# A change to a kernel

A Trainium2 kernel in raw Bass. Each change is traced through the code before it is run; then its result is given, and at the end why.

## The inputs

From the reference program:

~~~python
D_MODEL = 1024
BATCH = 1
SEQ = 256
DEPTH = 1
D_MIX = D_MODEL
CONV_WIDTH = D_MIX // 2
CONV_GROUPS = 8
CONV_K = 3
GLA_WIDTH = D_MIX - CONV_WIDTH
GLA_HEADS = 4
GLA_DV = GLA_WIDTH // GLA_HEADS
GLA_DK = GLA_DV // 2
GLA_RANK = 16
GLA_NORMALIZER = 16.0
GLA_CHUNK = 64
N_EXPERTS = 32
TOP_K = 4
D_FF = D_MODEL
SWIGLU_LIMIT = 7.0
SWIGLU_ALPHA = 1.702
MOE_BLOCK = 256
RMS_EPS = 1e-5
D_IN = 3 * CONV_WIDTH + 2 * GLA_HEADS * GLA_DK + 2 * GLA_WIDTH + GLA_RANK
kernel_name = "hybrid_conv_gla_moe_block"
_drawn_inputs = setup_inputs
def setup_inputs(seed: int = 0) -> dict:
    key = jax.random.key(seed)
    ks = jax.random.split(key, 17)
    f32 = jnp.float32
    def nrm(k, shape, scale):
        return jax.random.normal(k, shape, f32) * scale
    return {
        "x": nrm(ks[0], (BATCH, SEQ, D_MODEL), 1.0),
        "norm_mix_g": 1.0 + nrm(ks[1], (DEPTH, D_MODEL), 0.02),
        "w_in": nrm(ks[2], (DEPTH, D_MODEL, D_IN), D_MODEL ** -0.5),
        "conv_w": nrm(ks[3], (DEPTH, CONV_K, CONV_WIDTH), CONV_K ** -0.5),
        "w_gk_up": nrm(ks[4], (DEPTH, GLA_RANK, GLA_HEADS * GLA_DK), GLA_RANK ** -0.5),
        "b_gk_up": nrm(ks[5], (DEPTH, GLA_HEADS * GLA_DK), 0.1),
        "gla_norm_g": 1.0 + nrm(ks[6], (DEPTH, GLA_DV), 0.02),
        "w_out": nrm(ks[7], (DEPTH, D_MIX, D_MODEL), D_MIX ** -0.5),
        "norm_ffn_g": 1.0 + nrm(ks[8], (DEPTH, D_MODEL), 0.02),
        "w_router": nrm(ks[9], (DEPTH, D_MODEL, N_EXPERTS), D_MODEL ** -0.5),
        "b_router": nrm(ks[10], (DEPTH, N_EXPERTS), 0.01),
        "w_gate_up": nrm(ks[11], (DEPTH, N_EXPERTS, D_MODEL, 2 * D_FF), D_MODEL ** -0.5),
        "b_gate_up": nrm(ks[12], (DEPTH, N_EXPERTS, 2 * D_FF), 0.02),
        "w_down": nrm(ks[13], (DEPTH, N_EXPERTS, D_FF, D_MODEL), D_FF ** -0.5),
        "b_down": nrm(ks[14], (DEPTH, N_EXPERTS, D_MODEL), 0.02),
        "norm_final_g": 1.0 + nrm(ks[15], (D_MODEL,), 0.02),
    }
def setup_inputs(seed=0):
    import zlib
    import numpy as np
    out = dict(_drawn_inputs(seed))
    spreads = {}
    factors = {'gla_norm_g': 3.248,
     'b_router': 2.917,
     'b_gate_up': 6.225,
     'b_down': 7.204,
     'norm_final_g': 2.868}
    for name, (base, spread) in spreads.items():
        noise = np.random.default_rng([zlib.crc32(name.encode()), seed]).standard_normal(out[name].shape)
        drawn = base * np.exp(spread * noise) if base else spread * noise
        out[name] = jnp.asarray(drawn.astype(out[name].dtype))
    for name, factor in factors.items():
        out[name] = (out[name] * factor).astype(out[name].dtype)
    return out
~~~

## The kernel

This version passes the check below. Parts that the changes do not touch are left out, as marked.

~~~python
import numpy as np
import concourse.bass as bass
from concourse import mybir
from contextlib import ExitStack
P = 128
D = 1024
T = 256
TT = T // P
KT = D // P
CONV = 512
CT = CONV // P
TAPS = 3
HEADS = 4
DK = 64
DV = 128
PAIRS = HEADS // 2
CH = 64
NCH = T // CH
RANK = 16
QUAD = 32
# ... lines 21 to 33 left out
COL_BGK, COL_GLA, COL_CONV, COL_FFN = 0, 2, 3, 3 + TAPS * CT
NCOLS = COL_FFN + KT
FIRST_KS = ((0, 1), (1, 2), (2, 4), (4, KT))
GPAD = 64
CHUNK = 4096
SLOT_BYTES = 4 * CHUNK
RING = 12
BIG = 3.0e38
# ... lines 42 to 47 stand in the diff
ORDER = (FREE, 2, 3, 4, 5, 6, 7, 8, 9, 0, 1, 10)
IN_PARTS = {10: 2, 12: 4, 13: 2, 14: 2, 15: 2, 16: 2, 17: 2}
QUARTER = 256
BY_K = CHUNK // KT
# ... lines 52 to 60 left out
def mix_slot(m):
    return m % MIX_SLOTS
# ... lines 63 to 66 left out
LOAD_ORDER = load_order()
# ... lines 68 to 77 left out
        self.first, self.odd = first, odd
# ... lines 79 to 90 left out
    for g, (it, j) in enumerate(LOAD_ORDER):
# ... lines 92 to 106 left out
def build(nc, x, x_cols, cols_in, w_qk, w_in, w_gk_down, w_gk_up, w_out, w_router, b_router, w_expert, b_gate_up, w_down_last, b_down, norm_final_g, out):
# ... lines 108 to 117 left out
    with ctx:
        def sem(name):
            return ctx.enter_context(nc.semaphore(name))
        def at(name, shape, offset, dt=f32):
            return nc.alloc_sbuf_tensor_at(name, shape, dt, offset=LOW + offset)
        def row(names, offset, limit):
            made = []
            for name, shape, dt in names:
                made.append(at(name, shape, offset, dt))
                offset += -(-4 * int(np.prod(shape[1:])) // 32) * 32
            assert offset <= limit, (names[0][0], offset, limit)
            return made
        def slot_at(i):
            return KEPT + ORDER.index(i) * SLOT_BYTES
# ... lines 132 to 136 left out
        y_t = at("y_t", [P, KT, T], 8192)
# ... lines 138 to 160 left out
        table_f = at("table_f", [1, 2 * TABLE], table_at)
        br_bc, lg, left, ex = row((
            ("br_bc", [P, E], f32), ("lg", [P, TT, E], f32), ("left", [P, TT, E], f32),
            ("ex", [P, TT, E], f32)), 18432, 20480)
        gk, la, lb, e_neg, e_rem, k_rem, reset, wgk, gkl = row((
            ("gk", [P, PAIRS, T], f32), ("la", [P, PAIRS, T], f32), ("lb", [P, PAIRS, T], f32),
# ... lines 167 to 178 stand in the diff
        g_t, sil, conv, u_t = row((
            ("g_t", [P, HEADS, T], f32), ("sil", [P, HEADS, T], f32), ("conv", [P, CT, T], f32),
            ("u_t", [P, CT, T], f32)), slot_at(9), slot_end(9))
        junk = at("junk", [P, D], slot_at(9))
        diag = at("diag", [P, TT, P], slot_at(9) + 2 * 4096)
        g_h, u_pad, wr, wr_g, bc, parts_sb, ident4 = row((
# ... lines 185 to 188 left out
        h_t = g_h[:, GPAD:GPAD + KT * T].rearrange("p (k t) -> p k t", k=KT)
# ... lines 190 to 201 left out
        bank = [ctx.enter_context(nc.psum_tensor(f"bank{i}", [P, 512], f32)) for i in range(4)]
# ... lines 203 to 209 left out
        s_small = sem("small_loaded")
# ... lines 211 to 213 left out
        s_slot = [sem(f"slot{i}_loaded") for i in range(RING)]
# ... lines 215 to 218 left out
        s_v0 = sem("v_weights_first_half_loaded")
# ... lines 220 to 232 left out
        s_pj = sem("projected")
        s_pk = sem("v_kept")
        s_pkd = sem("projection_scaled")
# ... lines 236 to 241 stand in the diff
        s_cs = sem("log_sums_ready")
        s_ex = sem("decays_ready")
        s_dec = sem("decayed_ready")
        s_kt = sem("k_transposed")
        s_krow = sem("k_row_ready")
        s_kv = sem("kv_ready")
        s_st = sem("state_ready")
        s_sc = sem("scores_ready")
        s_sck = sem("scores_kept")
        s_mask = sem("scores_masked")
        s_o = sem("o_ready")
# ... lines 253 to 261 stand in the diff
        s_partk = sem("partial_logits_kept")
        s_id4 = sem("stacked_identity_ready")
        s_lg = sem("logits_ready")
# ... lines 265 to 311 left out
        s_fin = sem("out_ready_dve")
        s_fin1 = sem("out_ready_act")
        s_slot1x = sem("slot_table_ready")
# ... lines 315 to 328 stand in the diff
        @block.sync
        def _(sp):
            for i, (k0, k1) in enumerate(FIRST_KS):
                c = slice(GPAD + k0 * T if i else 0, GPAD + k1 * T)
                src = x_cols[P * c.start:P * c.stop].rearrange("(p n) -> p n", p=P)
                sp.dma_start(g_h[:, c], src).then_inc(s_xc[i], 16)
            sp.dma_start(wgk[:, :, :], w_gk_down.rearrange("p (k r) -> p k r", k=KT)).then_inc(s_small, 16)
            sp.dma_start(wgu[:, :, :], w_gk_up.rearrange("r (a p) -> r a p", p=P)).then_inc(s_small, 16)
            for t in range(TT):
                sp.dma_start(xs[:, t, :], x_v[:, t, :]).then_inc(s_x[t], 16)
            for c in range(1, MIX_CHUNKS):
                if c == MIX_SLOTS:
                    sp.dma_start(ring[FREE][:, :], w_expert[0, 0][:, 0:CHUNK]).then_inc(s_slot[FREE], 16)
                if c >= MIX_SLOTS:
                    sp.wait_ge(s_pj, PROJ.index((c - MIX_SLOTS, 1)) + 1)
                src = w_in[c - 1] if c < WO else w_out[c - WO]
                if c == VV:
                    h = slice(0, CHUNK // 2)
                    sp.dma_start(ring[mix_slot(VV)][:, h], src[:, h]).then_inc(s_v0, 16)
                    h = slice(CHUNK // 2, CHUNK)
                    sp.dma_start(ring[mix_slot(VV)][:, h], src[:, h]).then_inc(s_slot[mix_slot(VV)], 16)
                    continue
                sp.dma_start(ring[mix_slot(c)][:, :], src).then_inc(s_slot[mix_slot(c)], 16)
            def load(it, j, e, c=slice(0, CHUNK)):
                at_c = slice(j % 2 * CHUNK + c.start, j % 2 * CHUNK + c.stop)
                if isinstance(e, int):
                    src = w_expert[e, j // 2][:, at_c]
                else:
                    src = w_expert[ds(e, 1), j // 2, :, at_c].rearrange("e p n -> p (e n)")
                sp.dma_start(ring[expert_slot(it, j)][:, c], src).then_inc(s_slot[expert_slot(it, j)], 16)
            def load_loop():
                with sp.Fori(LOOP_FROM, LOOP_TO, 2) as first:
                    for odd in range(2):
                        for i in range(ITEM_CHUNKS // 2):
                            sp.wait_ge(s_used, first * ITEM_CHUNKS + (odd * ITEM_CHUNKS + 2 * i + 1 - RING + 1))
# ... lines 364 to 381 stand in the diff
                        sp.wait_ge(s_ygla, 2)
                    elif g == 7:
# ... lines 384 to 390 stand in the diff
                        sp.wait_ge(s_op, 4)
                    elif g == 11:
                        sp.wait_ge(s_lg, 2)
                    elif g not in IN_PARTS:
                        sp.wait_ge(s_used, g - RING + 1)
                    if g in IN_PARTS:
                        parts = IN_PARTS[g]
# ... lines 398 to 408 left out
                    elif (it, j) in PIECES:
                        ends = PIECES[it, j]
                        for p in range(len(ends) - 1):
                            c = slice(ends[p], ends[p + 1])
                            at_c = slice(j % 2 * CHUNK + ends[p], j % 2 * CHUNK + ends[p + 1])
                            src = w_down_last[j - 4][:, c] if (it, j // 4) == (E - 1, 1) else w_expert[it, j // 2][:, at_c]
                            sp.dma_start(ring[expert_slot(it, j)][:, c], src).then_inc(s_piece[it, j][p], 16)
# ... lines 416 to 440 left out
            def link(ins):
                steps[0] += 1
                ins.then_inc(s_pool, 1)
                pool.wait_ge(s_pool, steps[0])
# ... lines 445 to 485 left out
        def _(act_e):
            act_e.preload_act_table_set("natural_log_exp_and_others")
            for i, (k0, k1) in enumerate(FIRST_KS):
                c = slice(k0 * HALF, k1 * HALF)
                src = w_qk[P * c.start:P * c.stop].rearrange("(p n) -> p n", p=P)
                act_e.dma_start(ring[mix_slot(QK)][:, c], src).then_inc(s_qk[i], 16)
            act_e.dma_start(cols[:, :], cols_in).then_inc(s_cols, 16)
# ... lines 493 to 496 left out
            def rsqrt(t, total, plus):
                roots[0] += 1
                c = slice(t, t + 1)
                act_e.activation(lnv[:, c], total, ACT.Ln, scale=1.0 / D, bias=plus).then_inc(s_lv, 1)
                act_e.wait_ge(s_lv, roots[0])
                act_e.activation(root[:, c], lnv[:, c], ACT.Exp, scale=-0.5).then_inc(s_rs, 1)
# ... lines 503 to 515 left out
            def keep_v(n):
                i = PROJ[n][1]
                act_e.wait_ge(s_pj, n + 1)
                act_e.activation(v_row[:, i, :], bank[n % 4][:, :], ACT.Copy, scale=rstd[:, i:i + 1]).then_inc(s_pk, 1)
            act_e.wait_ge(s_gkb, 1)
            act_e.activation(la[:, :, :], gk[:, :, :], ACT.Abs).then_inc(s_sp, 1)
            act_e.wait_ge(s_sp, 1)
            act_e.activation(lb[:, :, :], la[:, :, :], ACT.Exp, scale=-1.0).then_inc(s_sp, 1)
            act_e.wait_ge(s_sp, 2)
            act_e.activation(la[:, :, :], lb[:, :, :], ACT.Ln, bias=one_c[:, 0:1]).then_inc(s_ln, 1)
            keep_v(3)
            act_e.wait_ge(s_cs, 1)
            act_e.activation(e_pos[:, :, :], lb[:, :, :], ACT.Exp, scale=1.0 / NORMALIZER).then_inc(s_ex, 1)
# ... lines 529 to 540 stand in the diff
                act_e.activation(o, bank[5 + i][:, :].rearrange("p (a t) -> p a t", a=2), ACT.Ln,
# ... lines 542 to 547 stand in the diff
                act_e.copy(h_t[:, k0:k1, t * P:(t + 1) * P],
                           dst_bank[:, c0:c0 + (k1 - k0) * P].rearrange("p (a t) -> p a t", t=P)).then_inc(s_trA, 1)
            def square_part(i, c0, c1, junk):
                act_e.wait_ge(s_x2, 2 + i + 1)
# ... lines 552 to 559 left out
            act_e.copy(parts_sb[:, :], bank[4][:, P:2 * P]).then_inc(s_partk, 1)
# ... lines 561 to 569 left out
            act_e.activation(ex[:, :, :], ex[:, :, :], ACT.Exp).then_inc(s_le, 1)
            for f in range(2):
                act_e.wait_ge(s_xg, 1)
                act_e.copy(x_row[:, f * 256:(f + 1) * 256], bank[3][:, f * 256:(f + 1) * 256]).then_inc((s_xr_a, s_xr)[f], 1)
            act_e.preload_act_table_set("sigmoid_and_others")
            def keep_gathered(it):
                act_e.wait_ge(s_xg, it + 1)
                act_e.copy(x_row[:, :], bank[3][:, :]).then_inc(s_xr, 1)
            def keep_p_t(it):
                act_e.wait_ge(s_pt, it + 1)
                act_e.copy(p_t_of(it)[:, :], bank[3][:, 0:T]).then_inc(s_ptk, 1)
            def keep_gate_up(it, h):
                act_e.wait_ge(s_used, used_after(it, 2 * h + 1))
                act_e.copy(gu_sb[:, h, :], bank[h][:, :]).then_inc(s_guk, 1)
            def sigmoid(it, h):
                act_e.wait_ge(s_gl, it * 2 + (h + 1))
                act_e.activation(act_of(it)[:, 4 * h:4 * h + 4, :], gu_b[:, 0, :, :], ACT.Sigmoid, scale=ALPHA).then_inc(s_sig, 1)
            def keep_z(it):
                act_e.wait_ge(s_dn, it + 1)
                act_e.copy(z[:, :], bank[0][:, :]).then_inc(s_z, 1)
# ... lines 590 to 652 left out
            def scale(t, c0, c1):
                act_e.activation(y_out[:, t, c0:c1], y_out[:, t, c0:c1], ACT.Copy, scale=rstd[:, t:t + 1]).then_inc(s_fin1, 1)
# ... lines 655 to 661 left out
        def _(dve):
            steps = [0]
            def link(ins):
                steps[0] += 1
                ins.then_inc(s_dve, 1)
                dve.wait_ge(s_dve, steps[0])
            made = [0]
            def rstd_of(t, total, plus):
                c = slice(t, t + 1)
                dve.tensor_scalar(var[:, c], total, -0.5 / D, plus, ALU.mult, ALU.add).then_inc(s_rstd, 1)
# ... lines 672 to 676 left out
                dve.scalar_tensor_tensor(out=rstd[:, c], in0=tmp2[:, c], scalar=1.5, in1=root[:, c],
                                         op0=ALU.add, op1=ALU.mult).then_inc(s_rstd, 1)
                dve.wait_ge(s_rstd, made[0] + 3)
                made[0] += 3
            for i, (k0, k1) in enumerate(FIRST_KS):
                dve.wait_ge(s_xc[i], 16)
                for k in range(k0, k1):
                    dve.tensor_scalar(h_t[:, k, :], h_t[:, k, :], g_mix[:, k:k + 1], None, ALU.mult).then_inc(s_h, 1)
# ... lines 685 to 691 left out
            dve.tensor_copy(bc[:, :], bank[7][:, 0:T]).then_inc(s_bck, 1)
            dve.wait_ge(s_bck, 1)
            def twice(row):
                return row[:, :].rearrange("p (a t) -> p a t", a=1).broadcast_to([P, 2, T])
            def keep_scaled(n):
                what, i = PROJ[n]
                dve.wait_ge(s_pj, n + 1)
# ... lines 699 to 711 stand in the diff
            ins.then_inc(s_gkb, 1)
            dve.wait_ge(s_const, 2)
            dve.wait_ge(s_ln, 1)
            link(dve.scalar_tensor_tensor(out=lb[:, :, :], in0=gk[:, :, :], scalar=0.0, in1=la[:, :, :],
                                          op0=ALU.min, op1=ALU.subtract))
# ... lines 717 to 723 left out
            dve.tensor_tensor(gk_c, lb_c[:, :, CH - 1:CH].broadcast_to([P, PAIRS * NCH, CH]), lb_c,
                              ALU.subtract).then_inc(s_cs, 1)
            dve.wait_ge(s_pkd, 3)
            dve.wait_ge(s_ex, 1)
            dve.scalar_tensor_tensor(out=q_dec[:, :, :], in0=qk[:, 0, :, :], scalar=DK ** -0.5, in1=e_pos[:, :, :],
                                     op0=ALU.mult, op1=ALU.mult).then_inc(s_dec, 1)
            dve.wait_ge(s_ex, 2)
# ... lines 731 to 739 stand in the diff
                for c in range(2):
                    r = slice(CH * c, CH * (c + 1))
                    dve.tensor_copy(sc[r, :, b:HEADS:2, r], src[r, :, :, r]).then_inc(s_sck, 1)
            for n in range(NCH - 1):
                dve.wait_ge(s_kv, n + 1)
                kv = bank[(6, 7, 4)[n]][:, :].rearrange("p (a b v) -> p a b v", a=PAIRS, b=2)
                for b in range(2):
# ... lines 747 to 749 left out
                    else:
                        for a in range(PAIRS):
                            last = (n + 1) * CH - 1
                            ins = dve.scalar_tensor_tensor(out=state[r, n, a, b, :], in0=state[r, n - 1, a, b, :],
                                                           scalar=e_pos[r, a, last:last + 1], in1=kv[r, a, b, :],
                                                           op0=ALU.mult, op1=ALU.add)
                ins.then_inc(s_st, 1)
# ... lines 757 to 775 stand in the diff
                        src = u_pad[:, c, j:j + T]
                        if j == 0:
                            ins = dve.tensor_scalar(conv[:, c, :], src, w, None, ALU.mult)
                        else:
# ... lines 780 to 786 stand in the diff
                link(dve.tensor_tensor(o_r[:, r, :], bank[(7, 4)[i]][:, :].rearrange("p (a t) -> p a t", a=2),
# ... lines 788 to 797 stand in the diff
                              ALU.mult).then_inc(s_wr, 1)
            dve.tensor_reduce(ident4[:, :], ident[:, :].rearrange("p (c e) -> p e c", c=SPLITS), AX.X, ALU.add).then_inc(s_id4, 1)
            def add_out(n, t, c0, c1, src):
                dve.wait_ge(s_op, n + 1)
                dve.tensor_tensor(xs[:, t, c0:c1], xs[:, t, c0:c1], src, ALU.add).then_inc(s_x2, 1)
# ... lines 803 to 833 left out
            dve.tensor_copy(h_t[:, 6:8, P:T], bank[6][:, 2 * P:4 * P].rearrange("p (a t) -> p a t", a=2)).then_inc(s_trD, 1)
# ... lines 835 to 845 left out
            dve.tensor_tensor(gates[:, :, :], ex[:, :, :],
                              ngt[:, :].rearrange("p (t a) -> p t a", a=1).broadcast_to([P, TT, E]), ALU.mult).then_inc(s_gtk, 1)
# ... lines 848 to 857 left out
            def keep_turned(it):
                dve.wait_ge(s_xT, it + 1)
                g = cols[:, COL_FFN:COL_FFN + KT].rearrange("p (a f s) -> p a f s", a=2, s=1)
                dve.tensor_tensor(x_t_of(it)[:, :, :].rearrange("p (a f) s -> p a f s", a=2),
                                  bank[3][:, :].rearrange("p (f a s) -> p a f s", f=4, a=2),
                                  g.broadcast_to([P, 2, 4, SLOTS]), ALU.mult).then_inc(s_xt, 1)
# ... lines 864 to 941 left out
            def times_g(h, t, done):
                def part(x):
# ... lines 944 to 976 left out
            def mean_square(t):
                c = slice(t, t + 1)
                dve.wait_ge(s_sq, 3 + t)
                dve.tensor_scalar(var[:, c], ssh[:, 1, c], 1.0 / D, tmp2[:, c], ALU.mult, ALU.add).then_inc(s_tot, 1)
# ... lines 981 to 992 left out
        def _(pe):
            mm = nc.tensor.matmul
            pe.wait_ge(s_ones, 1)
# ... lines 996 to 1045 stand in the diff
                    pe.wait_ge(s_h, k + 1)
                    for m in ms:
                        ins = mm(bank[m // 2][:, m % 2 * T:(m % 2 + 1) * T], w[:, k, m * P:(m + 1) * P], h_t[:, k, :],
                                 start=k == 0 and m % 2 == 0, stop=k == KT - 1, skip_group_check=True)
                return ins
            for i, (k0, k1) in enumerate(FIRST_KS):
                pe.wait_ge(s_qk[i], 16)
                if k1 < KT:
                    project_qk(range(4), range(k0, k1))
# ... lines 1055 to 1080 stand in the diff
                for b in range(2):
                    h = 2 * a + b
                    ins = mm(bank[(6, 7, 4)[n]][DK * b:DK * (b + 1), h * DV:(h + 1) * DV],
                             k_row[r, n // 2, a * P + b * DK:a * P + (b + 1) * DK],
# ... lines 1085 to 1092 left out
            for b in range(2):
                if b == 1:
                    pe.wait_ge(s_st, 1)
                r = slice(DK * b, DK * (b + 1))
                for a in range(PAIRS):
                    for t in range(TT):
                        for c in range(2):
                            c0 = (a * TT + t) * P + c * CH
                            tokens = slice(t * P + c * CH, t * P + (c + 1) * CH)
# ... lines 1102 to 1109 stand in the diff
                    for t in range(TT):
                        h = 2 * a + b
                        c0 = a * T + t * P
                        mm(bank[(7, 4)[b]][:, c0:c0 + P], v_row[:, t, h * DV:(h + 1) * DV], sc[:, t, h, :],
                           start=a == 0 and t == 0, stop=False, skip_group_check=True)
            for a in range(PAIRS):
                for n in range(1, NCH):
                    for b in range(2):
                        r = slice(DK * b, DK * (b + 1))
                        c0 = a * T + n * CH
                        ins = mm(bank[(7, 4)[b]][:, c0:c0 + CH], state[r, n - 1, a, b, :], q_dec[r, a, n * CH:(n + 1) * CH],
# ... lines 1121 to 1134 stand in the diff
                    mm(bank[1][:, 0:P], ones[:, :], before[:, :], start=True, stop=True)
            def out_project(t, n, q, js, last):
                w = ring[mix_slot(WO + n)][:, :].rearrange("p (q k c) -> p q k c", q=2, k=KT)[:, q, :, :]
                if (t, n, q) == (0, 1, 0):
                    pe.wait_ge(s_slot[mix_slot(WO + 1)], 16 * 2)
                ks = list(range(CT, KT)) + list(range(CT))
# ... lines 1141 to 1147 stand in the diff
                             start=j == 0, stop=j == KT - 1)
                if last:
                    ins.then_inc(s_op, 1)
            def transpose_x(t, k0, k1, ready):
# ... lines 1152 to 1169 left out
            def sum_parts():
                pe.wait_ge(s_partk, 1)
                mm(bank[4][:, 0:E], parts_sb[:, :], ident4[:, :], start=True, stop=True).then_inc(s_lg, 1)
# ... lines 1173 to 1199 left out
            mm(bank[5][:, 0:E], before[:, :], chosen[:, 0, :], start=True, stop=True).then_inc(s_rk, 1)
# ... lines 1201 to 1321 left out
            def scatter(it):
                pe.wait_ge(s_z, number(it) + 1)
                first = isinstance(it, int) and it == 0
# ... lines 1325 to 1462 left out
def _lay_out(inputs):
# ... lines 1464 to 1467 left out
    qk = w[:, :, col0[QK]:col0[QK] + 512].reshape(P, CHUNK)
# ... lines 1469 to 1471 left out
    first = [np.concatenate([g_mix, columns[:, 0:FIRST_KS[0][1] * T]], axis=1)]
# ... lines 1473 to 1484 left out
    last = np.asarray(inputs["w_down"])[0, E - 1].reshape(KT, P, 2, 2, QUARTER)
# ... lines 1486 to 1508 left out
~~~

## The check

Each version is built for the chip and then run in the instruction-level simulator with its race detector on. The run must end, and the outputs must be finite and agree with the reference within bounds. A version can fail by a data race, a semaphore race, a deadlock, NaN or inf, wrong values, a read of memory that it has not written, or a refusal by the build. The simulator fills memory that was never written with NaN and refuses most reads of bytes that still belong to an earlier tile. The race detector takes semaphore waits and drains, with what follows from them, as order. Queue order serves between TensorE's matmuls and transposes, except in the row-tile case below; on another engine it does not order a compute instruction's write after an earlier compute instruction's read, whatever the distance. It also counts as data races, when nothing orders them, two engines on one PSUM bank and 32-partition quadrant, reads included; two matmuls from different row tiles of one tiling mode into one bank and quadrant; and two Pool instructions in which different Q7 cores both read or both write the same 16 partitions, the cores being counted from each operand's start partition. A wait on an engine's compute instruction covers its earlier compute instructions. Most reads of SBUF or PSUM bytes last written under another tensor's name are refused, padding included.

## Change 1, to the kernel above

~~~diff
--- before.py
+++ after.py
@@ -42,6 +42,8 @@
 MIX_CHUNKS = 8
 MIX_SLOTS = 6
 QK, VV, GG, UU, CC, BB, WO = range(7)
+BLOCKED = (GG, UU, CC, BB)
+PRODUCTS, SUMS, PARTS, QUADS = 7, 4, 4, 4
 ITEM_CHUNKS = 6
 HALF = 512
 FREE = 11
@@ -167,12 +169,15 @@
             ("e_neg", [P, PAIRS, T], f32), ("e_rem", [P, PAIRS, T], f32), ("k_rem", [P, PAIRS, T], f32),
             ("reset", [P, PAIRS * NCH, CH], f32), ("wgk", [P, KT, QUAD], f32), ("gkl", [P, T], f32)),
             slot_at(6), slot_end(6))
-        qk, k_dec, q_dec, e_pos, k_row, wgu, bc2 = row((
+        qk, k_dec, q_dec, e_pos, k_row, wgu = row((
             ("qk", [P, 2, PAIRS, T], f32), ("k_dec", [P, PAIRS, 2, T], f32), ("q_dec", [P, PAIRS, T], f32),
-            ("e_pos", [P, PAIRS, T], f32), ("k_row", [P, TT, PAIRS * P], f32), ("wgu", [P, PAIRS, P], f32), ("bc2", [P, T], f32)),
+            ("e_pos", [P, PAIRS, T], f32), ("k_row", [P, TT, PAIRS * P], f32), ("wgu", [P, PAIRS, P], f32)),
             slot_at(7), slot_end(7))
         o_r = qk[:, :, :, :].rearrange("p a b t -> p (a b) t")
         o_sq = k_dec[:, :, :, :].rearrange("p a b t -> p (a b) t")
+        h_sums = at("h_sums", [P, 4, 4, P], slot_at(6))
+        parts_of = at("parts_of", [P, PARTS, 2, P], slot_at(6) + 8192)
+        w_sum = at("w_sum", [P, 4, 2 * P], slot_at(6) + 12288)
         v_row, state, sc = row((
             ("v_row", [P, TT, HEADS * DV], f32), ("state", [P, NCH - 1, PAIRS, 2, DV], f32),
             ("sc", [P, TT, HEADS, P], f32)), slot_at(8), slot_end(8))
@@ -236,6 +241,12 @@
         s_diag = sem("rstd_diagonal_ready")
         s_bc = sem("rstd_spread")
         s_bck = sem("rstd_spread_kept")
+        s_prod = sem("block_product_ready")
+        s_sum = sem("weight_sum_ready")
+        s_hs = sem("h_half_scaled")
+        s_ts = sem("h_sum_ready")
+        s_part = sem("block_product_kept")
+        s_quad = sem("quadrant_ready")
         s_gk = sem("gk_ready")
         s_gkb = sem("gk_biased")
         s_ln = sem("softplus_ready")
@@ -253,9 +264,9 @@
         s_osq = sem("o_squared")
         s_ms = sem("o_mean_ready")
         s_or = sem("o_rsqrt_ready")
-        s_sg = sem("silu_exp_ready")
+        s_sg = sem("sigmoid_of_g_ready")
+        s_sil = sem("silu_ready")
         s_ygla = sem("y_gla_ready")
-        s_yconv = sem("y_conv_ready")
         s_op = sem("out_projected")
         s_x2 = sem("x2_ready")
         s_parts = sem("partial_logits_ready")
@@ -315,14 +326,22 @@
         s_out = sem("out_stored")
         s_dve = sem("dve_step")
         s_pool = sem("pool_step")
-        PROJ = [(QK, 0), (QK, 1), ("gk", 0), (VV, 0), (VV, 1), (GG, 0), (GG, 1),
-                (UU, 0), (UU, 1), (CC, 0), (CC, 1), (BB, 0), (BB, 1)]
+        PROJ = [(QK, 0), (QK, 1), ("gk", 0), (VV, 0), (VV, 1)]
+        BLOCK_BANKS = ((1, 2), (3, 0), (1, 2), (3, 0))
         OUT_BANK = (5, 6, 1, 2, 7)
         TURN_BANK = ((0, 3), (0, 6))
         def two_tiles(n):
             return bank[n % 4][:, :].rearrange("p (a t) -> p a t", a=2)
         def chunk_view(c, k):
             return ring[mix_slot(c)][:, :].rearrange("p (k n) -> p k n", k=k)
+        def w_block(c, m, half):
+            return chunk_view(BLOCKED[c], KT)[:, 4 * half:4 * half + 4, 2 * P * m:2 * P * (m + 1)]
+        def h_block(half, t):
+            return h_t[:, 4 * half:4 * half + 4, t * P:(t + 1) * P]
+        def quad_of(x, m, t):
+            return x[:, 2 * m:2 * m + 2, t * P:(t + 1) * P]
+        def region(c, b, r):
+            return bank[BLOCK_BANKS[c][b]][:, r * 2 * P:(r + 1) * 2 * P]
         def weights(it, j):
             return ring[expert_slot(it, j)][:, :].rearrange("p (k a n) -> p k a n", k=4, a=2)
         block = ctx.enter_context(nc.Block())
@@ -364,18 +383,17 @@
                             sp.dma_start(ring_pair[odd * ITEM_CHUNKS // 2 + i][:, :],
                                          w_expert[ds(first + odd, 1), i].rearrange("e p n -> p (e n)")).then_inc(
                                              s_slot[signal_slot(InLoop(first, odd), 2 * i)], 16)
-            for g, (it, j) in enumerate(LOAD_ORDER):
+            for g in [0, 1, 2, 7, 3, 4, 5, 6] + list(range(8, len(LOAD_ORDER))):
+                it, j = LOAD_ORDER[g]
                 if it in PAIRED:
                     if g == LOOP_FROM * ITEM_CHUNKS:
                         load_loop()
                     continue
                 if g > 0:
                     if g < 5:
-                        sp.wait_ge(s_pj, PROJ.index((g + 1, 1)) + 1)
+                        sp.wait_ge(s_prod, PRODUCTS * g)
                     elif g == 5:
-                        sp.wait_ge(s_dec, 3)
-                        sp.wait_ge(s_ex, 3)
-                        sp.wait_ge(s_kt, 1)
+                        sp.wait_ge(s_quad, QUADS * len(BLOCKED))
                     elif g == 6:
                         sp.wait_ge(s_o, 2)
                         sp.wait_ge(s_ms, 2)
@@ -384,7 +402,7 @@
                         sp.wait_ge(s_o, 2)
                     elif g == 8:
                         sp.wait_ge(s_ygla, 2)
-                        sp.wait_ge(s_yconv, 2)
+                        sp.wait_ge(s_quad, QUADS * len(BLOCKED))
                     elif g == 9:
                         sp.wait_ge(s_op, 3)
                     elif g == 10:
@@ -529,12 +547,26 @@
             act_e.activation(e_neg[:, :, :], lb[:, :, :], ACT.Exp, scale=-1.0 / NORMALIZER).then_inc(s_ex, 1)
             act_e.activation(e_rem[:, :, :], gk[:, :, :], ACT.Exp, scale=1.0 / NORMALIZER).then_inc(s_ex, 1)
             keep_v(4)
-            act_e.wait_ge(s_pkd, 5)
-            act_e.activation(sil[:, :, :], g_t[:, :, :], ACT.Exp, scale=-1.0).then_inc(s_sg, 1)
+            def keep_part(c, p, product, src):
+                act_e.wait_ge(s_prod, PRODUCTS * c + product)
+                act_e.copy(parts_of[:, p, :, :], src.rearrange("p (a t) -> p a t", a=2)).then_inc(s_part, 1)
+            def keep_parts(c):
+                act_e.wait_ge(s_quad, QUADS * c)
+                keep_part(c, 0, 1, region(c, 0, 0))
+                keep_part(c, 1, 3, region(c, 1, 0))
+                keep_part(c, 2, 4, region(c, 1, 1))
+                keep_part(c, 3, 5, region(c, 0, 0))
+            keep_parts(0)
+            act_e.preload_act_table_set("sigmoid_and_others")
+            act_e.wait_ge(s_quad, QUADS)
+            act_e.activation(sil[:, :, :], g_t[:, :, :], ACT.Sigmoid).then_inc(s_sg, 1)
+            act_e.preload_act_table_set("natural_log_exp_and_others")
+            keep_parts(1)
             for i in range(2):
                 act_e.wait_ge(s_o, i + 1)
                 act_e.activation(o_sq[:, 2 * i:2 * i + 2, :], bank[(7, 4)[i]][:, :].rearrange("p (a t) -> p a t", a=2),
                                  ACT.Square).then_inc(s_osq, 1)
+            keep_parts(2)
             for i in range(2):
                 act_e.wait_ge(s_ms, i + 1)
                 o = o_r[:, 2 * i:2 * i + 2, :]
@@ -542,6 +574,7 @@
                                  scale=1.0 / DV, bias=eps_c[:, 0:1]).then_inc(s_ol, 1)
                 act_e.wait_ge(s_ol, i + 1)
                 act_e.activation(o, o, ACT.Exp, scale=-0.5).then_inc(s_or, 1)
+            keep_parts(3)
             def keep_x2(n, t, k0, k1, dst_bank):
                 act_e.wait_ge(s_tr, n + 1)
                 c0 = k0 % 4 * P
@@ -699,13 +732,49 @@
                 if what == "gk":
                     dve.tensor_tensor(gkl[:, :], bank[n % 4][:, 0:T], bc[:, :], ALU.mult).then_inc(s_pkd, 1)
                     return
-                if what == UU:
-                    dve.wait_ge(s_bck, 2)
-                dst = qk[:, i, :, :] if what == QK else {GG: g_t, UU: u_t}[what][:, 2 * i:2 * i + 2, :]
-                dve.tensor_tensor(dst, two_tiles(n), twice(bc2 if what == UU else bc), ALU.mult).then_inc(s_pkd, 1)
+                dve.tensor_tensor(qk[:, i, :, :], two_tiles(n), twice(bc), ALU.mult).then_inc(s_pkd, 1)
+            def scale_h(t):
+                dve.wait_ge(s_pj, PROJ.index((VV, t)) + 1)
+                c = slice(t * P, (t + 1) * P)
+                dve.tensor_tensor(h_t[:, :, c], h_t[:, :, c], bc[:, c].rearrange("p (k t) -> p k t", k=1).broadcast_to([P, KT, P]),
+                                  ALU.mult).then_inc(s_hs, 1)
+            def sum_1(c):
+                dve.wait_ge(s_slot[mix_slot(BLOCKED[c])], 16)
+                if c > 0:
+                    dve.wait_ge(s_prod, PRODUCTS * (c - 1) + 3)
+                dve.tensor_tensor(w_sum[:, :, :], w_block(c, 1, 0), w_block(c, 1, 1), ALU.add).then_inc(s_sum, 1)
+            def sum_3(c):
+                dve.tensor_tensor(w_block(c, 1, 0), w_block(c, 0, 0), w_block(c, 1, 0), ALU.subtract).then_inc(s_sum, 1)
+            def sum_2(c):
+                dve.wait_ge(s_sum, SUMS * c + 1)
+                dve.wait_ge(s_prod, PRODUCTS * c + 1)
+                dve.tensor_tensor(w_block(c, 0, 0), w_sum[:, :, :], w_block(c, 0, 0), ALU.subtract).then_inc(s_sum, 1)
+            def sum_4(c):
+                dve.wait_ge(s_sum, SUMS * c + 3)
+                dve.wait_ge(s_prod, PRODUCTS * c + 2)
+                dve.tensor_tensor(w_block(c, 0, 1), w_block(c, 0, 1), w_block(c, 0, 0), ALU.subtract).then_inc(s_sum, 1)
+            def quadrant(c, m, t, product, src, part):
+                dst = quad_of((g_t, u_t, u_pad[:, :, TAPS - 1:], y_t)[c], m, t)
+                dve.wait_ge(s_prod, PRODUCTS * c + product)
+                ins = dve.tensor_tensor(dst, src.rearrange("p (a t) -> p a t", a=2), parts_of[:, part, :, :], ALU.add)
+                if BLOCKED[c] in (CC, BB):
+                    link(ins)
+                    ins = dve.tensor_tensor(dst, dst, quad_of(u_t if BLOCKED[c] == CC else conv, m, t), ALU.mult)
+                ins.then_inc(s_quad, 1)
+            def quad_11(c):
+                dve.wait_ge(s_part, PARTS * c + 1)
+                quadrant(c, 0, 0, 2, region(c, 0, 1), 0)
+            def quad_22(c):
+                dve.wait_ge(s_part, PARTS * c + 3)
+                link(dve.tensor_tensor(parts_of[:, 1, :, :], parts_of[:, 1, :, :], parts_of[:, 2, :, :], ALU.add))
+                quadrant(c, 1, 1, 5, region(c, 0, 0), 1)
+            def quad_21(c):
+                dve.wait_ge(s_part, PARTS * c + 4)
+                quadrant(c, 1, 0, 6, region(c, 1, 1), 3)
+            def quad_12(c):
+                quadrant(c, 0, 1, 7, region(c, 1, 0), 3)
             for n in (2, 0, 1):
                 keep_scaled(n)
-            dve.tensor_tensor(bc2[:, :], bc[:, :], bc[:, :], ALU.mult).then_inc(s_bck, 1)
             dve.wait_ge(s_gk, 1)
             for a in range(PAIRS):
                 ins = dve.tensor_scalar(gk[:, a, :], bank[4][:, a * T:(a + 1) * T], cols[:, a:a + 1], None, ALU.add)
@@ -731,9 +800,27 @@
             dve.tensor_tensor(k_dec[:, :, 0, :], qk[:, 1, :, :], e_neg[:, :, :], ALU.mult).then_inc(s_dec, 1)
             dve.wait_ge(s_ex, 3)
             dve.tensor_tensor(k_rem[:, :, :], qk[:, 1, :, :], e_rem[:, :, :], ALU.mult).then_inc(s_dec, 1)
+            scale_h(0)
+            sum_1(0)
+            sum_3(0)
+            scale_h(1)
+            dve.wait_ge(s_hs, 2)
+            dve.tensor_tensor(h_sums[:, 0, :, :], h_block(0, 1), h_block(0, 0), ALU.subtract).then_inc(s_ts, 1)
+            dve.tensor_tensor(h_sums[:, 1, :, :], h_block(1, 1), h_block(0, 1), ALU.subtract).then_inc(s_ts, 1)
+            sum_2(0)
+            dve.wait_ge(s_ts, 1)
+            dve.tensor_tensor(h_sums[:, 2, :, :], h_block(1, 1), h_sums[:, 0, :, :], ALU.subtract).then_inc(s_ts, 1)
+            dve.wait_ge(s_ts, 3)
+            dve.tensor_tensor(h_sums[:, 3, :, :], h_block(1, 0), h_sums[:, 2, :, :], ALU.subtract).then_inc(s_ts, 1)
+            sum_4(0)
             dve.wait_ge(s_kt, 1)
             dve.tensor_copy(k_row[:, :, :].rearrange("p t n -> p (t n)"), bank[5][:, :]).then_inc(s_krow, 1)
-            keep_scaled(5)
+            quad_11(0)
+            sum_1(1)
+            quad_22(0)
+            quad_21(0)
+            sum_3(1)
+            quad_12(0)
             def keep_scores(b):
                 dve.wait_ge(s_sc, b + 1)
                 src = bank[5 + b][:, :].rearrange("p (a t c) -> p t a c", a=PAIRS, t=TT)
@@ -757,19 +844,19 @@
                 dve.wait_ge(s_st, n + 1)
             keep_scores(0)
             keep_scores(1)
-            keep_scaled(6)
+            sum_2(1)
+            sum_4(1)
+            quad_11(1)
+            sum_1(2)
             dve.wait_ge(s_sg, 1)
-            link(dve.tensor_scalar(sil[:, :, :], sil[:, :, :], 1.0, None, ALU.add))
-            link(dve.reciprocal(sil[:, :, :], sil[:, :, :]))
-            link(dve.tensor_tensor(sil[:, :, :], sil[:, :, :], g_t[:, :, :], ALU.mult))
-            link(dve.tensor_scalar(sil[:, :, :], sil[:, :, :], cols[:, COL_GLA:COL_GLA + 1], None, ALU.mult))
-            for n in (7, 8):
-                keep_scaled(n)
-            for i in range(2):
-                r = slice(2 * i, 2 * i + 2)
-                dve.wait_ge(s_pkd, 6 + i)
-                dve.wait_ge(s_pj, 10 + i)
-                link(dve.tensor_tensor(u_pad[:, r, TAPS - 1:], two_tiles(9 + i), u_t[:, r, :], ALU.mult))
+            dve.wait_ge(s_quad, QUADS)
+            dve.scalar_tensor_tensor(out=sil[:, :, :], in0=sil[:, :, :], scalar=cols[:, COL_GLA:COL_GLA + 1], in1=g_t[:, :, :],
+                                     op0=ALU.mult, op1=ALU.mult).then_inc(s_sil, 1)
+            sum_3(2)
+            quad_22(1)
+            quad_21(1)
+            quad_12(1)
+            def convolve(i):
                 for j in range(TAPS):
                     for c in range(2 * i, 2 * i + 2):
                         w = cols[:, COL_CONV + j * CT + c:COL_CONV + j * CT + c + 1]
@@ -780,7 +867,22 @@
                             ins = dve.scalar_tensor_tensor(out=conv[:, c, :], in0=src, scalar=w, in1=conv[:, c, :],
                                                            op0=ALU.mult, op1=ALU.add)
                     link(ins)
-                link(dve.tensor_tensor(conv[:, r, :], conv[:, r, :], twice(bc), ALU.mult))
+            sum_2(2)
+            sum_4(2)
+            dve.wait_ge(s_quad, 2 * QUADS)
+            quad_11(2)
+            sum_1(3)
+            sum_3(3)
+            quad_22(2)
+            quad_21(2)
+            dve.wait_ge(s_quad, 2 * QUADS + 3)
+            convolve(1)
+            quad_12(2)
+            dve.wait_ge(s_quad, 2 * QUADS + 4)
+            convolve(0)
+            sum_2(3)
+            sum_4(3)
+            dve.wait_ge(s_sil, 1)
             for i in range(2):
                 r = slice(2 * i, 2 * i + 2)
                 dve.wait_ge(s_or, i + 1)
@@ -788,10 +890,10 @@
                                        o_r[:, r, :], ALU.mult))
                 dve.tensor_tensor(y_t[:, CT + i:KT:2, :], o_r[:, r, :], sil[:, i:HEADS:2, :],
                                   ALU.mult).then_inc(s_ygla, 1)
-            for i in range(2):
-                r = slice(2 * i, 2 * i + 2)
-                dve.wait_ge(s_pj, 12 + i)
-                dve.tensor_tensor(y_t[:, r, :], two_tiles(11 + i), conv[:, r, :], ALU.mult).then_inc(s_yconv, 1)
+            quad_11(3)
+            quad_22(3)
+            quad_21(3)
+            quad_12(3)
             dve.wait_ge(s_late, 16 * 2)
             dve.tensor_tensor(wr_g[:, :, :], wr[:, :, :],
                               cols[:, COL_FFN:COL_FFN + KT].rearrange("p (k a) -> p k a", a=1).broadcast_to([P, KT, E]),
@@ -996,50 +1098,68 @@
             for _ in range(8):
                 mm(bank[7][:, 0:P], ones[:, :], ones[:, :], start=True, stop=True)
             pe.wait_ge(s_const, 1)
-            def project(n, ks=range(KT)):
-                what, i = PROJ[n]
-                dst = bank[n % 4]
-                if 0 not in ks:
-                    pass
-                elif n in (7, 8):
-                    pe.wait_ge(s_pk, n - 6)
-                elif n >= 4:
-                    pe.wait_ge(s_pkd, min(n - 2, 3) if n < 7 else n - 5)
-                if what == "gk":
-                    pe.wait_ge(s_small, 16 * 2)
-                    for r in range(KT * QUAD // P):
-                        for c in range(P // QUAD):
-                            k = r * (P // QUAD) + c
-                            ins = mm(dst[c * QUAD:(c + 1) * QUAD, 0:T], wgk[:, k, :], h_t[:, k, :],
-                                     start=r == 0, stop=r == KT * QUAD // P - 1)
+            def project_gk():
+                pe.wait_ge(s_small, 16 * 2)
+                for r in range(KT * QUAD // P):
+                    for c in range(P // QUAD):
+                        k = r * (P // QUAD) + c
+                        ins = mm(bank[2][c * QUAD:(c + 1) * QUAD, 0:T], wgk[:, k, :], h_t[:, k, :],
+                                 start=r == 0, stop=r == KT * QUAD // P - 1)
+                ins.then_inc(s_pj, 1)
+            def project_v(t, ks):
+                w = chunk_view(VV, KT)
+                for k in ks:
+                    if t == 0 and k == 0:
+                        pe.wait_ge(s_v0, 16)
+                    if t == 0 and k == KT // 2:
+                        pe.wait_ge(s_slot[mix_slot(VV)], 16)
+                    if t == 1 and k == 0:
+                        pe.wait_ge(s_pkd, 2)
+                    ins = mm(bank[(3, 0)[t]][:, :], h_t[:, k, t * P:(t + 1) * P], w[:, k, :], start=k == 0, stop=k == KT - 1)
+                if KT - 1 in ks:
                     ins.then_inc(s_pj, 1)
-                    return
-                if i == 0 and 0 in ks:
-                    if what == VV:
-                        pe.wait_ge(s_v0, 16)
-                    else:
-                        pe.wait_ge(s_slot[mix_slot(what)], 16)
-                w = chunk_view(what, KT)
-                if what == VV:
-                    for k in ks:
-                        if i == 0 and k == KT // 2:
-                            pe.wait_ge(s_slot[mix_slot(VV)], 16)
-                        ins = mm(dst[:, :], h_t[:, k, i * P:(i + 1) * P], w[:, k, :], start=k == 0, stop=k == KT - 1)
-                    if KT - 1 not in ks:
-                        return
+            def multiply(dst, w, h, first, last):
+                for m in range(2):
+                    for k in range(4):
+                        ins = mm(dst[:, m * P:(m + 1) * P], w[:, k, m * P:(m + 1) * P], h[:, k, :],
+                                 start=first and m == 0 and k == 0, stop=last and k == 3, skip_group_check=True)
+                ins.then_inc(s_prod, 1)
+            def project_blocked(c):
+                pe.wait_ge(s_slot[mix_slot(BLOCKED[c])], 16)
+                if c == 0:
+                    pe.wait_ge(s_pkd, 3)
+                    pe.wait_ge(s_hs, 1)
+                elif c == 1:
+                    pe.wait_ge(s_pk, 2)
                 else:
-                    for m in range(2):
-                        for k in range(KT):
-                            if (m, k) == (1, KT // 2):
-                                if n == 6:
-                                    pe.wait_ge(s_pk, 2)
-                                elif n == 8:
-                                    pe.wait_ge(s_st, 3)
-                                elif n == 12:
-                                    pe.wait_ge(s_slot[mix_slot(WO)], 16)
-                            ins = mm(dst[:, m * T:(m + 1) * T], w[:, k, (2 * i + m) * P:(2 * i + m + 1) * P],
-                                     h_t[:, k, :], start=k == 0, stop=k == KT - 1)
-                ins.then_inc(s_pj, 1)
+                    pe.wait_ge(s_quad, QUADS * (c - 1))
+                multiply(region(c, 0, 0), w_block(c, 0, 0), h_block(0, 0), True, False)
+                multiply(region(c, 0, 1), w_block(c, 0, 1), h_block(1, 0), False, True)
+                pe.wait_ge(s_sum, SUMS * c + 1)
+                if c == 0:
+                    pe.wait_ge(s_ts, 1)
+                multiply(region(c, 1, 0), w_sum, h_sums[:, 0, :, :], True, False)
+                pe.wait_ge(s_sum, SUMS * c + 2)
+                if c == 0:
+                    pe.wait_ge(s_ts, 2)
+                multiply(region(c, 1, 1), w_block(c, 1, 0), h_sums[:, 1, :, :], False, False)
+                pe.wait_ge(s_sum, SUMS * c + 3)
+                pe.wait_ge(s_part, PARTS * c + 1)
+                if c == 0:
+                    pe.wait_ge(s_ts, 3)
+                multiply(region(c, 0, 0), w_block(c, 0, 0), h_sums[:, 2, :, :], False, True)
+                pe.wait_ge(s_part, PARTS * c + 3)
+                if c == 0:
+                    pe.wait_ge(s_ts, 4)
+                multiply(region(c, 1, 1), w_block(c, 1, 1), h_sums[:, 3, :, :], False, True)
+                pe.wait_ge(s_sum, SUMS * c + 4)
+                if c == 0:
+                    pe.wait_ge(s_pk, 2)
+                elif c == 1:
+                    pe.wait_ge(s_st, 3)
+                elif c == 3:
+                    pe.wait_ge(s_slot[mix_slot(WO)], 16)
+                multiply(region(c, 1, 0), w_block(c, 0, 1), h_block(1, 1), False, True)
             def project_qk(ms, ks):
                 w = chunk_view(QK, KT)
                 for k in ks:
@@ -1055,26 +1175,25 @@
                 else:
                     project_qk((0, 1), range(k0, k1)).then_inc(s_pj, 1)
                     project_qk((2, 3), range(k0, k1)).then_inc(s_pj, 1)
-            project(2)
+            project_gk()
             pe.wait_ge(s_diag, 2)
             for t in range(TT):
                 ins = mm(bank[7][:, t * P:(t + 1) * P], ones[:, :], diag[:, t, :], start=True, stop=True)
             ins.then_inc(s_bc, 1)
-            project(3, range(2))
+            project_v(0, range(2))
             pe.wait_ge(s_pkd, 1)
             for a in range(PAIRS):
                 ins = mm(bank[4][:, a * T:(a + 1) * T], wgu[:, a, :], gkl[:, :], start=True, stop=True)
             ins.then_inc(s_gk, 1)
-            project(3, range(2, KT))
-            project(4)
+            project_v(0, range(2, KT))
+            project_v(1, range(KT))
             pe.wait_ge(s_dec, 3)
             for t in range(TT):
                 for a in range(PAIRS):
                     ins = nc.tensor.transpose(bank[5][:, (t * PAIRS + a) * P:(t * PAIRS + a + 1) * P],
                                               k_rem[:, a, t * P:(t + 1) * P], ident[:, :])
             ins.then_inc(s_kt, 1)
-            project(5)
-            project(6)
+            project_blocked(0)
             pe.wait_ge(s_krow, 1)
             def outer(n, a):
                 r = slice(CH * (n % 2), CH * (n % 2 + 1))
@@ -1102,8 +1221,7 @@
                             ins = mm(bank[5 + b][c * CH:(c + 1) * CH, c0:c0 + CH], k_dec[r, a, 0, tokens],
                                      q_dec[r, a, tokens], start=True, stop=True)
                 ins.then_inc(s_sc, 1)
-            project(7)
-            project(8)
+            project_blocked(1)
             pe.wait_ge(s_mask, 2)
             for b in range(2):
                 for a in range(PAIRS):
@@ -1121,14 +1239,12 @@
                                  start=False, stop=a == 1 and n == NCH - 1, skip_group_check=True)
                         if a == 1 and n == NCH - 1:
                             ins.then_inc(s_o, 1)
-            project(9)
-            project(10)
+            project_blocked(2)
             for i in range(2):
                 pe.wait_ge(s_osq, i + 1)
                 mm(bank[5 + i][:, :], ones[:, :], o_sq[:, 2 * i:2 * i + 2, :].rearrange("p a t -> p (a t)"),
                    start=True, stop=True).then_inc(s_ms, 1)
-            project(11)
-            project(12)
+            project_blocked(3)
             pe.wait_ge(s_ygla, 2)
             def idle(n):
                 for _ in range(n):
@@ -1141,7 +1257,9 @@
                 for j in js:
                     k = ks[j]
                     if t == 0 and n == 0 and k in (0, 2):
-                        pe.wait_ge(s_yconv, k // 2 + 1)
+                        pe.wait_ge(s_quad, QUADS * 3 + k + 1)
+                    if t == 1 and n == 0 and k == 0:
+                        pe.wait_ge(s_quad, QUADS * 4)
                     dst = bank[OUT_BANK[4 if (t, n, q) == (1, 1, 1) else 2 * t + n]]
                     c0 = 0 if (t, n) == (1, 1) else 256 * q
                     ins = mm(dst[:, c0:c0 + 256], y_t[:, k, t * P:(t + 1) * P], w[:, k, :],
~~~

### Trace

1. Hunks in order.
- Constants `BLOCKED`, `PRODUCTS=7`, `SUMS=PARTS=QUADS=4`.
- `bc2` removed; `h_sums`, `parts_of`, `w_sum` laid over slot 6.
- New semaphores `s_prod`, `s_sum`, `s_hs`, `s_ts`, `s_part`, `s_quad`, `s_sil`; `s_yconv` removed.
- `PROJ` cut to 5 entries; `BLOCK_BANKS`; views `w_block`, `h_block`, `quad_of`, `region`.
- SP: load 7 moved ahead of load 3; waits on `s_prod` and `s_quad`.
- ACT: `keep_parts(0..3)` copy PSUM regions; Sigmoid replaces Exp.
- DVE: `scale_h`, `sum_1..4`, `h_sums`, `quad_*`, `convolve`, one fused silu operation.
- PE: `project_gk`, `project_v`, `multiply`, `project_blocked`; `out_project` waits on `s_quad`.

2. Does the overlay fit slot 6 (16384 bytes)? `h_sums` is 4·4·128·4 = 8192 bytes at 0, over `gk, la, lb, e_neg` (2048 each). `parts_of` is 4096 bytes at 8192, over `e_rem, k_rem`. `w_sum` is 4096 bytes at 12288, over `reset` (2048), `wgk` (1024), `gkl` (1024). The end is 16384 exactly.

3. Are the old tenants finished before the overlay is written?
- `w_sum`: `scale_h(0)` waits `s_pj >= 4`, an increment on PE later than the reads of `wgk` and `gkl`. The reader of `reset` is in lines left out.
- `h_sums`: `s_ex >= 3` covers ACT's reads of `lb` and `gk`; `dve.wait_ge(s_hs, 2)` covers DVE's own read of `e_neg`.
- `parts_of`: ACT waits `s_prod >= 1`, which follows PE's `s_dec >= 3` wait and the transposes of `k_rem`.
Each new name is written by `sum_1`, the four `h_sums` lines or `keep_part` before its first read.

4. Is the arithmetic right? Write A(m,half) for `w_block` and B(half,t) for `h_block`.
- `w_sum` = S1 = A21+A22; S3 = A11−A21; S2 = S1−A11; S4 = A12−S2.
- `h_sums` = B12−B11 (T1), B22−B12 (T3), B22−T1 (T2), B21−T2.
- Products: 1 is A11·B11 into region (0,0); 2 is A12·B21 into (0,1); 3 is S1·T1 into (1,0); 4 is S3·T3 into (1,1); 5 adds S2·T2 onto (0,0); 6 adds A22·(B21−T2) onto (1,1); 7 adds S4·B22 onto (1,0).
- `quad_11` = products 1+2. `quad_22` = 3+4+(1+5). `quad_21` = (4+6)+(1+5). `quad_12` = (3+7)+(1+5). These are the Winograd identities.
- `start=first and m == 0 and k == 0` clears each bank's bits once, at products 1 and 3. Later first writes land on clear bits and overwrite; products 5 to 7 find set bits and add.
- `h_t` now carries `rstd`, so u·c holds it twice and b once, which replaces `bc2` and the removed `twice(bc)` multiply.
The values agree.

5. `scale_h(t)` rewrites `h_t` in place. For t=0 it waits `s_pj >= 4` and writes tokens 0..127, while `project_v(1)` reads 128..255. For t=1 it waits `s_pj >= 5`. The first closes on disjoint bytes, the second on the wait.

6. DVE neighbours `sum_1(0)` and `sum_3(0)`. `sum_1` reads `w_block(c, 1, 0)`: `tensor_tensor(w_sum, w_block(c, 1, 0), w_block(c, 1, 1), ALU.add)`. The next DVE instruction is `tensor_tensor(w_block(c, 1, 0), w_block(c, 0, 0), w_block(c, 1, 0), ALU.subtract)`, which writes ring slot 2, k 0..3, columns 256..511, the same bytes. Is there a wait between them? `sum_3` has no `wait_ge`, and `sum_1` is not passed through `link`. The first wait on `s_sum` in DVE's stream is in `sum_2`, later. The check does not accept queue order for a write after a read on VectorE. This is an unordered pair on every schedule, and it recurs at `sum_1(3)`, `sum_3(3)`. For c=1 the `link` in `quad_22(0)` lies between the two; for c=2 no wait between them names an instruction at or after `sum_1(2)`.

7. ACT's first copy against PE's second product, c=0, banks (1,2). `keep_part(0, 0, 1, region(0,0,0))` waits `s_prod >= 1` and reads bank 1, columns 0..255, all partitions. PE issues `multiply(region(c, 0, 1), ...)` straight after product 1 with no wait, writing bank 1, columns 256..511. Does either side wait for the other? ACT's wait covers product 1 only; PE's first `s_part` wait stands before product 5. The Trainium skill's page "PSUM — Partial Sum Buffer" states that two engines on one bank and quadrant collide even at different addresses, and that the guard must be by bank. The check counts this as a data race.

8. The same bank question for the other copies.
- `keep_part(0, 1, 3, ...)` reads bank 2, columns 0..255, after `s_prod >= 3`. Product 4 writes bank 2, columns 256..511, waiting only on `s_sum` and `s_ts`. Unordered.
- `quad_11(0)` reads bank 1 after `s_prod >= 2` and `s_part >= 1`, while product 5 writes bank 1 with no wait on `s_quad`. Unordered.
- `keep_part(0, 3, 5, ...)` on ACT and `quad_22(0)` on DVE both read region (0,0) after `s_prod >= 5`; DVE waits `s_part >= 3`, not 4. Two readers on one bank.
The pattern repeats for c=1 (banks 3,0), c=2 and c=3.

9. Semaphore counts and cycles.
- `s_sum` rises in the order `sum_1, sum_3, sum_2, sum_4`, matching PE's waits `4c+1..4c+4`. Totals: `s_prod` 28, `s_sum` 16, `s_part` 16, `s_quad` 16; the highest printed waits are 28, 16, 16, 16.
- `s_pkd` now reaches 3 and the printed waits are 1, 2, 3. SP's `PROJ.index((c - MIX_SLOTS, 1)) + 1` gives 2 and 5, both present.
- c=0: `sum_2(0)` needs `s_prod >= 1`, which needs `s_pkd`, `s_hs >= 1`, the slot load and PE's earlier waits, the last of them `s_dec >= 3`, which DVE gives before `sum_2(0)`. c=1: `s_sum >= 7` comes after `keep_scores`, whose `s_sc` precedes `project_blocked(1)`. c=3: PE needs `s_part >= 13`; ACT reaches it after `s_ms`, given before `project_blocked(3)`, and `s_quad >= 12`, which DVE gives before its `s_or` wait.
No cycle shows in the printed lines.

10. Consumers. For c=3 `s_quad` reaches 13 at (m0,t0), 14 at (m1,t1), 15 at (m1,t0), 16 at (m0,t1). `out_project` waits 13 for k=0, 15 for k=2 and 16 for t=1, which match. `convolve(1)` waits 11, after both m=1 quadrants; `convolve(0)` waits 12. SP's load g=1..4 waits `s_prod >= 7g`, after the last read of that weight slot. `parts_of` is reused after `s_quad >= 4c`.

11. Operand legality. `quadrant` has one PSUM input and one SBUF input. The matmul outputs of `multiply` are 128 columns inside one bank. The dtypes of `ring` and `g_h` and the full semaphore list are in lines left out.

12. Weighing. The values, the space and the wait counts hold. Step 6 is the first fault met: the write of `sum_3(0)` over bytes that `sum_1(0)` reads, certain on every schedule. Step 7 follows, ACT's read of bank 1 against PE's product 2, with more of that kind in step 8. All are of one class, so the run is expected to stop on a data race.

Verdict before the run: it fails with a data race (chance of passing: 3 in 100).

### Result

The version failed with a data race.

~~~text
PsumBankConflict: PSUM bank conflict (core 0): Activation READ(bank1) and the earlier PE WRITE(bank1) both use PSUM bank 1, partitions 0-31, and nothing orders them: the earlier instruction is PE instruction #88 and engine Activation is only synchronized with PE instructions through #80.
Prior Instruction I-1798 :  PE Matmult out=[dt.float32@bank1_set+384:[[512, 128], [1, 128]]] in=[dt.float32@g_h_137_set+1856:[[2112, 128], [1, 128]], dt.float32@ring0_49_set+7808:[[8192, 128], [1, 128]]] start_tensor_calc=False stop_tensor_calc=True tile_size=(128, 128) tile_position=(0, 0)  update:S[block_product_ready]++1
Current Instruction I-560 : ACT TensorCopy wait:S[block_product_ready]>=1 out=[dt.float32@parts_of_126_set:[[1024, 128], [1, 256]]] in=[dt.float32@bank1_set:[[512, 128], [1, 256]]]  update:S[block_product_kept]++1
~~~

## Trying a fix

Step 7 found it: Activation's read of bank 1 is ordered only through PE #80, product 1, while PE #88, product 2, writes that bank. Step 8's pairs need the same bank-wide order, and step 6's `sum_1`/`sum_3` pair needs a wait; all are mended.

~~~diff
--- before.py
+++ after.py
@@ -553,6 +553,6 @@
             def keep_parts(c):
                 act_e.wait_ge(s_quad, QUADS * c)
-                keep_part(c, 0, 1, region(c, 0, 0))
-                keep_part(c, 1, 3, region(c, 1, 0))
+                keep_part(c, 0, 2, region(c, 0, 0))
+                keep_part(c, 1, 4, region(c, 1, 0))
                 keep_part(c, 2, 4, region(c, 1, 1))
                 keep_part(c, 3, 5, region(c, 0, 0))
@@ -745,4 +745,5 @@
                 dve.tensor_tensor(w_sum[:, :, :], w_block(c, 1, 0), w_block(c, 1, 1), ALU.add).then_inc(s_sum, 1)
             def sum_3(c):
+                dve.wait_ge(s_sum, SUMS * c + 1)
                 dve.tensor_tensor(w_block(c, 1, 0), w_block(c, 0, 0), w_block(c, 1, 0), ALU.subtract).then_inc(s_sum, 1)
             def sum_2(c):
@@ -766,10 +767,10 @@
                 quadrant(c, 0, 0, 2, region(c, 0, 1), 0)
             def quad_22(c):
-                dve.wait_ge(s_part, PARTS * c + 3)
+                dve.wait_ge(s_part, PARTS * c + 4)
                 link(dve.tensor_tensor(parts_of[:, 1, :, :], parts_of[:, 1, :, :], parts_of[:, 2, :, :], ALU.add))
                 quadrant(c, 1, 1, 5, region(c, 0, 0), 1)
             def quad_21(c):
                 dve.wait_ge(s_part, PARTS * c + 4)
-                quadrant(c, 1, 0, 6, region(c, 1, 1), 3)
+                quadrant(c, 1, 0, 7, region(c, 1, 1), 3)
             def quad_12(c):
                 quadrant(c, 0, 1, 7, region(c, 1, 0), 3)
@@ -1146,4 +1147,5 @@
                 pe.wait_ge(s_sum, SUMS * c + 3)
                 pe.wait_ge(s_part, PARTS * c + 1)
+                pe.wait_ge(s_quad, QUADS * c + 1)
                 if c == 0:
                     pe.wait_ge(s_ts, 3)
~~~

Every copy now follows both products of its bank, product 5 follows `quad_11`, `quad_22` follows ACT's last copy, and `quad_21` follows product 7. The new risk is a cycle: `quad_11(3)` stands behind `s_or`, but ACT gives that before `keep_parts(3)`, and PE gives `s_ms` before `project_blocked(3)`. Each `sum_4(c)` precedes `quad_11(c)`, so no cycle shows. A hidden fault in left-out lines or in reading an unfinished sum remains possible; passing is likelier. Chance of passing: 77 in 100.

The patched version passed the check.

The run confirms the patch as a whole on the simulator; the patched version was not run on a chip. No run tested a hunk alone, so the cause's claim that the `sum_1`/`sum_3` pair "needs a wait" is not proven. The bank waits cure the fault. The try's "both products of its bank" holds only for the products issued before the copy: ACT's first three copies come before the bank's later products, and products 5 and 6 wait for those copies through `s_part`. The waits give up overlaps: ACT's copies with products 2 and 4, `quad_11` with product 5, `quad_22` with ACT's fourth copy, `quad_21` with product 7. PE could instead wait for `quad_21` before product 7.

## Why change 1 failed

The unit to guard is the bank and quadrant, whichever columns are touched. The rule stands in the Trainium skill's page "PSUM — Partial Sum Buffer".

Before the change, `project(n)` filled both halves of a bank and gave one `s_pj` increment after them. Readers waited for it.

By that page, a chip is harmed too where the two overlap in time: a collision error and wrong reads (not run).

The trace in hindsight. Step 7 decided it. Step 12 put another cause first: "Step 6 is the first fault met". The run stopped on step 7's pair.

Step 6's "an unordered pair on every schedule" was not borne out: no run reported that pair, and the patched version adds a wait to it together with the other hunks. No printed line of the failing version orders the pair at c=0, so what it means on a chip is unsettled.

Step 6's remark on c=2 is true: `dve.wait_ge(s_quad, QUADS)` lies between, but 4 covers only `quad_12(0)`, which is earlier than `sum_1(2)`.

The pairs of step 8 were not reported in the first run, and the patched version orders all three. Step 8 missed a fourth: `quad_21` reads bank 2 after product 6, while product 7 writes that bank with no wait for it. The patch orders that pair too. Step 3 left the reader of `reset` to left-out lines.

To carry over. When a change places two accumulators in column halves of one PSUM bank, check each ScalarE or VectorE access to one half against every access of another engine to that bank: matmuls into the other half that may still be running or be issued later, and reads by the other of the two engines. The order must cover the bank and quadrant, not only the product being read.
